# A change to a kernel

A Trainium2 kernel in Tile. Each change is traced through the code before it is run; then its result is given, and at the end why.

## The inputs

From the reference program:

~~~python
D_MODEL = 2048
BATCH = 1
SEQ = 256
DEPTH = 1
CONV_WIDTH = D_MODEL // 2
DW_CONV_SIZE = 31
SG_WIDTH = D_MODEL // 2
SG_CHUNK = 128
SG_GROUPS = 8
SG_GROUP_DIM = SG_WIDTH // SG_GROUPS
N_HEADS = D_MODEL // 128
N_KV_GROUPS = 4
HEADS_PER_GROUP = N_HEADS // N_KV_GROUPS
HEAD_DIM = D_MODEL // 32
CMP_BLOCK = 32
CMP_STRIDE = 16
CMP_HIDDEN = 4 * HEAD_DIM
SLC_BLOCK = 64
SLC_TOP_N = 16
WINDOW = 512
NSA_Q_BLOCK = 64
D_FF = 5632
FFN_CONV_SIZE = 3
A_IN = 2 * CONV_WIDTH
B_IN = 2 * SG_WIDTH
Q_IN = N_HEADS * HEAD_DIM
KV_IN = 6 * N_KV_GROUPS * HEAD_DIM
NSA_GATE_IN = 3 * N_HEADS
MERGE_IN = 3 * D_MODEL
N_IN = A_IN + B_IN + Q_IN + KV_IN + NSA_GATE_IN + MERGE_IN
EPS = 1e-6
NEG = -1e30
FORCE = 1e4
kernel_name = "hybrid_conformer_gmlp_nsa_block"
~~~

The reference program's inputs, by name, type and shape:

~~~text
x: float32 [1, 256, 2048]
norm_mix_pre: float32 [1, 2048]
norm_mix_post: float32 [1, 2048]
norm_ffn_pre: float32 [1, 2048]
norm_ffn_post: float32 [1, 2048]
w_in: float32 [1, 2048, 12848]
conv_a_w: float32 [1, 31, 1024]
conv_a_b: float32 [1, 1024]
ln_a_g: float32 [1, 1024]
ln_a_b: float32 [1, 1024]
w_a_out: float32 [1, 1024, 2048]
ln_b_g: float32 [1, 1024]
ln_b_b: float32 [1, 1024]
sg_w: float32 [1, 8, 128, 128]
sg_b: float32 [1, 8, 128]
w_b_out: float32 [1, 1024, 2048]
cmp_pe_k: float32 [1, 32, 64]
cmp_w1_k: float32 [1, 32, 64, 256]
cmp_w2_k: float32 [1, 256, 64]
cmp_pe_v: float32 [1, 32, 64]
cmp_w1_v: float32 [1, 32, 64, 256]
cmp_w2_v: float32 [1, 256, 64]
w_c_out: float32 [1, 1024, 2048]
w_o: float32 [1, 2048, 2048]
w_up: float32 [1, 2048, 11264]
ffn_conv_w: float32 [1, 3, 11264]
ffn_conv_b: float32 [1, 11264]
w_down: float32 [1, 5632, 2048]
~~~

## The kernel

This version passes the check below. Parts that the changes do not touch are left out, as marked.

~~~python
from collections import deque
from contextlib import ExitStack
import concourse.bass as bass
import concourse.tile as tile
from concourse import mybir
from concourse._compat import with_exitstack
F32 = mybir.dt.float32
R = mybir.dt.float32r
AF = mybir.ActivationFunctionType
ALU = mybir.AluOpType
AX = mybir.AxisListType
PSUM = bass.MemoryType.PSUM
D = 2048
T = 256
KT = 16
FF = 5632
NFT = FF // 128
EPS = 1e-6
EARLY = [(0, 1), (2, 3), (4, 5), (6, 7), (8, 9), (11, 12), (13, 14), (15, 16), (17, 18), (19, 20)]
PLAIN = [*range(22, 33), 10, 21, *range(33, NFT)]
MADE = [(0, 2), (0, 4), (0, 6), (0, 8), (1, 1), (1, 3), (1, 5), (1, 7)]
BA, BB, BC, BG = 2100, 2200, 2200, 2500
PR = 1000
NW0, _ = 9, 6
S1, S2, S3 = 6, 12, 14
TINY = 1e-30
NEG = -1e30
C_NMP, C_NFP, C_CW, C_CB, C_LG, C_LB, C_PK, C_PV, C_FW, C_FB = 0, 16, 32, 280, 288, 296, 304, 320, 336, 600
N_FP = 688
K_MK, K_CA, K_C1, K_BM, K_KM, K_RJ, K_ID, K_END = 0, 256, 288, 320, 448, 512, 516, 644
@with_exitstack
def block(ctx: ExitStack, tc: tile.TileContext, x, xf, fp, cst, rows, sgw, w1, w2, wf_a, wt_bv, wf_bu, wf_c,
          wt_vs, wf_q, wt_g, wt_p, wt_o, wf_up, wt_dn, wt_dq, out):
    nc = tc.nc
    V, S, PE, G = nc.vector, nc.scalar, nc.tensor, nc.gpsimd
    PZ = ctx.enter_context(tc.tile_pool(name="pz", bufs=1))
    P0 = ctx.enter_context(tc.tile_pool(name="p0", bufs=1))
    PS = ctx.enter_context(tc.tile_pool(name="ps", bufs=4, space=PSUM))
    marks = set()
    PB = {}
    def banks(single, double):
        if PB:
            PB["ctx"].close()
        PB["ctx"] = ctx.enter_context(ExitStack())
        PB["pool"] = PB["ctx"].enter_context(tc.tile_pool(name=f"pb{single}{len(marks)}", bufs=single, space=PSUM))
        PB["double"] = double
    def bank(shape, name):
        return PB["pool"].tile(shape, F32, tag="bg", name=name)
    def two_banks(shape, name):
        return PB["pool"].tile(shape, F32, tag="bg2", bufs=PB["double"], name=name)
    def row(i0, n):
        return bass.AP(tensor=rows.tensor, offset=rows.offset + i0, ap=[[0, 128], [1, n]])
    bg = deque()
    debt = [0.0]
    def pump(ns):
        debt[0] = min(debt[0], 0.0) + ns if not bg else debt[0] + ns
        while bg and debt[0] > 0:
            try:
                debt[0] -= next(bg[0])
            except StopIteration:
                bg.popleft()
    uid = [0]
    behind = []
    def fetch(src, n):
        uid[0] += 1
        raw = P0.tile([128, 1024], F32, tag="wraw", bufs=5, name=f"wraw{uid[0]}")
        fetched[0] = nc.sync.dma_start(raw[:, :n], src).ins
        return raw
    fetched = [None]
    def split2(raw):
        hi = P0.tile([128, 1024], R, tag="whi", bufs=4, name="s" + raw.name)
        lo = P0.tile([128, 1024], R, tag="wlo", bufs=4, name="r" + raw.name)
        for c in (slice(0, 512), slice(512, 1024)):
            with chained():
                a = S.activation(hi[:, c], raw[:, c], AF.Copy)
                v = V.tensor_sub(lo[:, c], raw[:, c], hi[:, c].bitcast(F32))
            chain[:] = [a.ins, v.ins]
        return hi, lo
    chain = []
    def chained():
        order = ExitStack()
        for ins in chain:
            order.enter_context(tc.issue_after(ins))
        return order
    def piece(src, n, into=None):
# ... lines 86 to 89 left out
        else:
            hi = P0.tile([128, 1024], R, tag="whi", bufs=4, name=f"whi{uid[0]}")
            lo = P0.tile([128, 1024], R, tag="wlo", bufs=4, name=f"wlo{uid[0]}")
# ... lines 93 to 101 left out
    def granule(src):
        return [piece(src[:, a:a + 1024], 1024) for a in (0, 1024)]
    def ftile(src, mov):
        hs = granule(src)
        ps = PS.tile([128, 2, T], F32, tag="acc", name=f"ps{uid[0]}")
        mm_f(ps, hs, mov)
        return ps
    def mm_f(ps, ws, mov):
        for run in lumps(ps, ws, mov):
            run()
    def lumps(ps, ws, mov, t=None):
        ts = slice(0, T) if t is None else slice(t * 128, t * 128 + 128)
        n = 8 * len(ws)
        m = 8 if n > 8 else 7
        def h(ks):
            for k in ks:
                c = (k % 8) * 128
                ins = PE.matmul(ps[:, :, ts], lhsT=ws[k // 8][0][:, c:c + 128], rhs=mov[:, k, :, ts],
                                start=(k == 0 and not t), stop=(k == n - 1), skip_group_check=t is not None).ins
            return ins
        def l(ks):
            for k in ks:
                c = (k % 8) * 128
                ins = PE.matmul(ps[:, 1, ts], lhsT=ws[k // 8][1][:, c:c + 128], rhs=mov[:, k, 0, ts], start=False,
                                stop=False, skip_group_check=True).ins
            return ins
        return [lambda: h(range(m)), lambda: l(range(n)), lambda: h(range(m, n))]
    pe_last = [None]
    def in_line(work, *args):
        with tc.issue_after(pe_last[0]):
            pe_last[0] = work(*args)
    def mm_t(ps, xh, xl, hi, lo, first, last):
        PE.matmul(ps, lhsT=xh, rhs=hi, start=first, stop=False)
        PE.matmul(ps, lhsT=xh, rhs=lo, start=False, stop=False)
        return PE.matmul(ps, lhsT=xl, rhs=hi, start=False, stop=last).ins
    def until(name):
        while name not in marks:
            try:
                debt[0] -= next(bg[0])
            except StopIteration:
                bg.popleft()
    def mark(name):
        marks.add(name)
        yield 0
    T1 = {}
    def fsum(ps, dst, scale=1.0, rb=None):
        t1 = T1["pool"].tile([128, T], F32, tag="q", bufs=T1["bufs"], name=f"t1_{uid[0]}")
        with tc.high_priority(offset=int(PR)):
            S.activation(t1, ps[:, 1], AF.Copy)
            V.tensor_add(t1 if rb is not None else dst, ps[:, 0], t1)
            if rb is not None:
                V.scalar_tensor_tensor(dst, t1, scale, rb, op0=ALU.mult, op1=ALU.mult)
    act_last = [None]
    def rsqrt(pool, var, n, nm):
        if n == T:
            y, t = q1("rsy" + nm), q1("rst" + nm)
        else:
            y = pool.tile([128, n], F32, tag=f"rs_y{n}", bufs=2, name="rsy" + nm)
            t = pool.tile([128, n], F32, tag=f"rs_t{n}", bufs=2, name="rst" + nm)
        act_last[0] = S.activation(y, var, AF.Sqrt).ins
        V.reciprocal(y, y)
        V.tensor_mul(t, y, y)
        V.scalar_tensor_tensor(t, t, -0.5, var, op0=ALU.mult, op1=ALU.mult)
        V.scalar_tensor_tensor(y, t, 1.5, y, op0=ALU.add, op1=ALU.mult)
        return y
    PZ.tile([128, 112], F32, name="fill")
    fps = PZ.tile([128, N_FP], F32, name="fps")
    idn = P0.tile([128, 128], F32, name="idn")
    P1c = ExitStack()
    P1 = P1c.enter_context(tc.tile_pool(name="p1", bufs=1))
    T1["pool"], T1["bufs"] = P1, 12
    def q1(name, shape=(128, T)):
        return P1.tile(list(shape), F32, tag="q", bufs=12, name=name)
    def s16(pool, shape, dt, name):
        return pool.tile(shape, dt, tag="s16", bufs=1 if pool is P0 else 3, name=name)
    def s8(shape, dt, name):
        return P1.tile(shape, dt, tag="s8", bufs=4, name=name)
    xt = s16(P1, [128, KT, T], F32, "xt")
    raws = []
    def xin(a, b, queue=nc.sync):
        with ExitStack() as after:
            if a >= 4:
                after.enter_context(tc.issue_after(fetched[0]))
            fetched[0] = queue.dma_start(xt[:, a:b], xf[:, a:b]).ins
    xin(0, 1, S)
    S.dma_start(fps[:, 0:C_CW], fp[:, 0:C_CW])
    xin(1, 2, S)
    raws.append(fetch(wt_bv[0, :, 0:512], 512))
    nc.sync.dma_start(raws[0][:, 512:], wt_bv[0, :, 512:])
    raws.append(fetch(wt_bv[1], 1024))
    for k in range(2, 5):
        if k % 2 == 0:
            xin(k, k + 2)
        raws.append(fetch(wt_bv[k], 1024))
    warm = PZ.tile([128, 1], F32, name="warm")
    G.memset(warm, 1.0)
# ... lines 198 to 200 left out
    wz = P1.tile([128, 512], mybir.dt.bfloat16, tag="q", bufs=12, name="wz")
    G.memset(wz, 1.0)
    wp0 = PS.tile([128, 512], F32, tag="acc", name="warm0")
    for i in range(int(NW0)):
        PE.matmul(wp0, lhsT=wz[:, 0:128], rhs=wz, start=True, stop=True)
    cs = P1.tile([128, K_END - 128], F32, name="cs")
    ones = P1.tile([128, 128], F32, name="ones")
    G.memset(ones, 1.0 / 1024)
    def diag(r, nm):
        dg = q1(f"dg{nm}", (128, 128)) if nm[0] == "h" else small(f"dg{nm}", (128, 128))
        return dg, V.tensor_scalar(dg, ident, r, None, op0=ALU.mult).ins
    def norm1(parts, nm, n=1):
        v = PZ.tile([128, n], F32, tag=f"ssv{n}", bufs=4, name="ssv" + nm)
        V.reduce_sum(v, parts, axis=AX.X)
        variance[0] = V.tensor_scalar(v, v, 1.0 / D, EPS, op0=ALU.mult, op1=ALU.add).ins
        return rsqrt(PZ, v, n, nm)
    variance = [None]
    junk = P0.tile([128, 512], mybir.dt.bfloat16, name="junk")
    hT = P0.tile([128, KT, 2, T], R, tag="hT", name="hT")
    def enter(k):
        w = fps[:, C_NMP + k:C_NMP + k + 1]
        with chained():
            a = S.activation(hT[:, k, 0], xt[:, k], AF.Copy, scale=w)
            v = V.scalar_tensor_tensor(hT[:, k, 1], xt[:, k], w, hT[:, k, 0].bitcast(F32), op0=ALU.mult,
                                       op1=ALU.subtract)
        chain[:] = [a.ins, v.ins]
    sq = s8([128, 4, T], F32, "sq")
    def square(k):
        i = k % 3 + 1 if k else 0
        with chained():
            a = S.activation(sq[:, i], xt[:, k], AF.Square)
            if k:
                v = V.tensor_add(sq[:, 0], sq[:, 0], sq[:, i])
                chain[:] = [a.ins, v.ins]
# ... lines 235 to 237 left out
    rh = PZ.tile([128, 2], F32, name="rh")
# ... lines 239 to 258 left out
    def rms_sum():
        ssp = bank([128, 2], "ssp")
        for t in range(2):
            in_line(lambda: PE.matmul(ssp[:, t:t + 1], lhsT=sq[:, 0, t * 128:t * 128 + 128], rhs=ones[:, 0:1],
                                      start=True, stop=True).ins)
        with tc.high_priority(offset=int(PR)):
            v = PZ.tile([128, 2], F32, tag="ssv2", bufs=4, name="ssvx")
            V.tensor_scalar(v, ssp, 1024.0 / D, EPS, op0=ALU.mult, op1=ALU.add)
            r0 = rsqrt(PZ, v, 2, "x")
            V.tensor_scalar(rh, r0, 0.5, None, op0=ALU.mult)
            return r0, [diag(r0[:, t:t + 1], f"h{t}")[0] for t in range(2)]
    def rms_all(dgs):
        rbp = bank([128, T], "rbp")
        for t in range(2):
            in_line(lambda: PE.matmul(rbp[:, t * 128:t * 128 + 128], lhsT=ones, rhs=dgs[t], start=True, stop=True).ins)
        with tc.high_priority(offset=int(PR)):
            S.activation(rb, rbp, AF.Copy, scale=1024.0)
    parts = []
    for k in range(2):
        enter(k)
        parts.append(split2(raws[k]))
    pv = {(cb, t): PS.tile([128, 512], F32, tag="acc", name=f"pv{cb}_{t}") for cb in range(2) for t in range(2)}
    tss = [slice(t * 128, t * 128 + 128) for t in range(2)]
    for k in range(KT):
# ... lines 283 to 302 left out
        if n < KT:
            if n >= 5:
                if n in (6, 8, 10):
                    xin(*{6: (6, 8), 8: (8, 12), 10: (12, 16)}[n])
                raws.append(fetch(wt_bv[n], 1024))
            enter(n)
            parts.append(split2(raws[n]))
            with tc.issue_after(fetched[0]):
                if n == 5:
# ... lines 312 to 320 left out
    def gelus(cb):
        for t in range(2):
            with tc.high_priority(offset=int(PR)):
                S.activation(vb[:, t, cb * 512:cb * 512 + 512], pv[cb, t], AF.Gelu, scale=r0[:, t:t + 1])
# ... lines 325 to 332 left out
    def lnb_gen():
        mv = P1.tile([128, 2, 2], F32, name="mv")
        st = P1.tile([128, 2, 2, 6], F32, name="bst")
# ... lines 336 to 340 left out
        var = P1.tile([128, 2], F32, name="bvar")
# ... lines 342 to 344 left out
        for t in range(2):
            V.tensor_scalar(vb[:, t], vb[:, t], mv[:, t, 0:1], r[:, t:t + 1], op0=ALU.subtract, op1=ALU.mult)
            yield 600
            for c in range(2):
# ... lines 349 to 353 left out
                yield 600
    bg.append(lnb_gen())
    bg.append(mark("vb"))
    G.memset(hb[:, :, 0:30], 0.0)
    At = s16(P1, [128, 8, 2, T], R, "At")
    def conv_gen(i):
        js = (2 * i, 2 * i + 1)
        def w(j, k):
            return fps[:, C_CW + j * 31 + k:C_CW + j * 31 + k + 1]
        for j in js:
            S.activation(ca[:, j], hb[:, j, 30:286], AF.Identity, bias=fps[:, C_CB + j:C_CB + j + 1],
                         scale=w(j, 30))
        for k in range(30):
            for j in js:
                V.scalar_tensor_tensor(ca[:, j], hb[:, j, k:k + T], w(j, k), ca[:, j], op0=ALU.mult,
                                       op1=ALU.add)
                yield 400
    def lna_gen():
        def total(acc, nm):
            ps = bank([128, T], "lnp" + nm)
            PE.matmul(ps, lhsT=ones, rhs=acc, start=True, stop=True)
            return ps
# ... lines 376 to 411 left out
    BUDGET = BA
    for j in range(8):
# ... lines 414 to 422 left out
        if j % 2:
            bg.append(conv_gen(j // 2))
        pump(BUDGET)
    bg.append(lna_gen())
    bg.append(mark("A"))
    BUDGET = BB
    ub = s8([128, 8, T], F32, "ub")
    Bt_box = {}
    def sg_gen(gi):
        ps = bank([128, 2, 128], f"psg{gi}")
        for t in range(2):
            PE.matmul(ps[:, t], lhsT=vb[:, t, gi * 128:gi * 128 + 128], rhs=rsg[:, 0, gi], start=True, stop=True)
        f = q1(f"sgf{gi}", (128, 2, 128))
        V.tensor_add(f, ps, rsg[:, 1, gi][:, None, :].to_broadcast([128, 2, 128]))
        u = ub[:, gi]
        V.tensor_mul(u, u, f.rearrange("p a t -> p (a t)"))
        yield 740
        Bt = Bt_box["t"]
        S.activation(Bt[:, gi, 0], u, AF.Copy)
        V.tensor_sub(Bt[:, gi, 1], u, Bt[:, gi, 0].bitcast(F32))
        yield 350
    Bt_box["t"] = s16(P1, [128, 8, 2, T], R, "Bt")
# ... lines 445 to 455 left out
    BUDGET = BC
# ... lines 457 to 461 left out
    kcb = P1.tile([128, 2, 32], F32, name="kcb")
    vbd = P1.tile([128, 2, 4, 128], F32, name="vbd")
# ... lines 464 to 470 left out
    def cmp_prep(kv):
# ... lines 472 to 474 left out
        for c in range(4):
            tmp = q1(f"bt{kv}{c}", (128, 4, 4, 16))
            G.memset(tmp[:, :, :, 15], 0.0)
            for i in range(4):
                jj = 4 * c + i
                V.tensor_scalar(tmp[:, i, :, 0:15], kd_t[:, kv, :, 2 * jj:2 * jj + 225:16], pe[:, jj:jj + 1], None,
                                op0=ALU.add)
                yield 150
            tf = tmp.rearrange("p i g n -> p i (g n)")
            S.activation(bk[:, 4 * c:4 * c + 4, 0], tf, AF.Copy)
            V.tensor_sub(bk[:, 4 * c:4 * c + 4, 1], tf, bk[:, 4 * c:4 * c + 4, 0].bitcast(F32))
            yield 350
    def cmp_gen(kv):
# ... lines 488 to 508 left out
        hid = P1.tile([128, 2, 64], F32, tag="hid", bufs=2, name=f"hid{kv}")
        for h in range(2):
            th = P1.tile([128, 64], F32, tag="hth", bufs=2, name=f"hth{kv}{h}")
# ... lines 512 to 536 left out
    sel = P1.tile([128, 64], F32, name="sel")
    with tc.issue_after(fetched[0]):
        V.tensor_add(sel, idn[:, 0:64], idn[:, 64:128])
    for kv in range(2):
        bg.append(cmp_prep(kv))
        bg.append(cmp_gen(kv))
    kkv = s8([128, 2, 1024], F32, "kkv")
    kk = kkv[:, 0].rearrange("p (g b t) -> p g b t", g=2, b=2)
# ... lines 545 to 549 left out
    gsg = P1.tile([128, 2, 48], F32, name="gsg")
    pvs = [[PS.tile([128, 304 if b == 0 else 256], F32, tag="acc", name=f"pvs{t}{b}") for b in range(2)]
           for t in range(2)]
    for b, (w, each, a0) in enumerate(((304, 3, 0), (256, 4, KT * 304))):
        for k0 in range(0, KT, each):
            ks = range(k0, min(k0 + each, KT))
            hi, lo = piece(wt_vs[:, a0 + k0 * w:a0 + (ks[-1] + 1) * w], len(ks) * w)
            for i, k in enumerate(ks):
                c = slice(i * w, i * w + w)
                for t in range(2):
                    ts = slice(t * 128, t * 128 + 128)
                    mm_t(pvs[t][b], hT[:, k, 0, ts], hT[:, k, 1, ts], hi[:, c], lo[:, c], k == 0, k == KT - 1)
            pump(BUDGET * len(ks) * w / 2240)
        for t in range(2):
            with tc.high_priority(offset=int(PR)):
# ... lines 565 to 568 left out
    V.tensor_scalar(gsgf, gsgf, 1.0, 0.5, op0=ALU.add, op1=ALU.mult)
# ... lines 570 to 575 left out
    def cmp_attn(qt):
# ... lines 577 to 583 left out
        m = P1.tile([128, 16], F32, tag="cm", name=f"cm{qt}")
        def bc(a):
            return a[:, None, :].to_broadcast([128, 16, 16])
        def bi(a):
            return a[:, :, None].to_broadcast([128, 16, 16])
        V.tensor_add(e, psf, bc(cs[:, K_CA + qt * 16:K_CA + qt * 16 + 16]))
        V.reduce_max(m, e, axis=AX.X)
# ... lines 591 to 595 left out
        V.reduce_sum(m, e, axis=AX.X)
        V.tensor_scalar(m, m, TINY, None, op0=ALU.max)
# ... lines 598 to 609 left out
    def in_turns(work):
        last = None
        for out, lhsT, rhs, start, stop in work:
            with ExitStack() as order:
                if last is not None:
                    order.enter_context(tc.issue_after(last))
                last = PE.matmul(out, lhsT=lhsT, rhs=rhs, start=start, stop=stop, skip_group_check=True).ins
    half = [slice(0, 64), slice(64, 128)]
    class Unit:
        def __init__(self, qt, gg, br):
            self.at = qt, gg, br
            self.nm = f"{qt}{gg}{br}"
        def scores(self):
# ... lines 623 to 629 left out
            m = self.m = P1.tile([128, 2, 8], F32, tag="am", bufs=2, name="am" + self.nm)
# ... lines 631 to 687 left out
    def attn():
        units = [Unit(qt, gg, br) for qt in range(2) for gg in range(2) for br in range(2)]
        yield from units[0].scores()
        for n, u in enumerate(units):
            if n + 1 < len(units):
                yield from units[n + 1].scores()
            yield from u.weights()
            if u.at[2] == 0:
                O = bank([128, 4, 128], "O" + u.nm)
            yield from u.values(O)
    for qt in range(2):
        bg.append(cmp_attn(qt))
    def alloc_C():
        Ct_box["t"] = s16(P1, [128, 8, 2, T], R, "Ct")
        Ct_box["ep"] = s16(P1, [128, 2, 2, 4, T], F32, "ep")
        banks(2, 1)
        yield 0
    def single():
        banks(4, 0)
        yield 0
    bg.append(alloc_C())
    bg.append(attn())
    bg.append(single())
    bg.append(mark("C"))
    BUDGET = BG
    mac = s16(P0, [128, 2, D], F32, "mac")
    mix = {}
    made = tc.dram_tile([len(MADE), 128, 2560], F32, name="made")
    def weight_sums():
        for n, (p, j) in enumerate(MADE):
            b, a, tt = (P1.tile([128, 1024], F32, tag=tag, name=f"{tag}{n}") for tag in ("sb", "sa", "st"))
            for x in (b, a):
                V.tensor_copy(x[:, 0:1], now[0][:, 0:1].bitcast(F32))
            G.dma_start(b, wt_dq[p, j][:, 0:1024])
            G.dma_start(a, wt_dq[p, j][:, 1024:])
            L, U = slice(0, 512), slice(512, 1024)
            yield
            V.tensor_sub(tt[:, L], b[:, L], a[:, U])
            yield
            V.tensor_sub(a[:, U], a[:, U], a[:, L])
            G.dma_start(made[n, :, 0:1024], a)
            yield
            V.tensor_sub(tt[:, U], b[:, L], a[:, U])
            G.dma_start(made[n, :, 1024:2048], tt)
            yield
            V.tensor_sub(b[:, U], b[:, U], tt[:, U])
            G.dma_start(made[n, :, 2048:], b[:, U])
            yield
            yield
    making, now = weight_sums(), [None]
    def branch(bi, act_of):
        for cb in range(4):
            pg = [PS.tile([128, 512], F32, tag="acc", name=f"pg{bi}{cb}{t}") for t in range(2)]
            for q in range(4):
                hs = granule(wt_g[(bi * 4 + cb) * 4 + q])
                for k in range(4 * q, 4 * q + 4):
                    hi, lo = hs[(k % 4) // 2]
                    c = slice((k % 2) * 512, (k % 2) * 512 + 512)
                    for t in range(2):
                        ts = slice(t * 128, t * 128 + 128)
                        mm_t(pg[t], hT[:, k, 0, ts], hT[:, k, 1, ts], hi[:, c], lo[:, c], k == 0, k == KT - 1)
                now[0] = hs[1][1]
                next(making, None)
                if q < 3:
                    pump(BUDGET)
            tgs = {}
            for t in range(2):
                for a in range(2):
                    tgs[t, a] = q1(f"mg{bi}{cb}{t}{a}")
                    with tc.high_priority(offset=int(PR)):
                        S.activation(tgs[t, a], pg[t][:, a * 256:a * 256 + 256], AF.Tanh, scale=rh[:, t:t + 1])
            marks.add("gates")
            pump(BUDGET)
            py = [PS.tile([128, 512], F32, tag="acc", name=f"py{bi}{cb}{t}") for t in range(2)]
            for q in range(2):
                hs = granule(wt_p[(bi * 4 + cb) * 2 + q])
                if cb == 0 and q == 0:
                    until("BAC"[bi])
                    if bi == 2:
                        mix["h"] = s16(P1, [128, KT, T], R, "mh")
                        mix["l"] = s16(P1, [128, KT, T], R, "ml")
                act = act_of()
                for k in range(4 * q, 4 * q + 4):
                    hi, lo = hs[(k % 4) // 2]
                    c = slice((k % 2) * 512, (k % 2) * 512 + 512)
                    for t in range(2):
                        ts = slice(t * 128, t * 128 + 128)
                        mm_t(py[t], act[:, k, 0, ts], act[:, k, 1, ts], hi[:, c], lo[:, c], k == 0, k == 7)
                now[0] = hs[1][1]
                next(making, None)
                if q == 0:
                    pump(BUDGET)
            for t in range(2):
                for a in range(2):
                    cc = slice(cb * 512 + a * 256, cb * 512 + a * 256 + 256)
                    y = mac[:, t, cc] if bi == 0 else tgs[t, a]
                    with tc.high_priority(offset=int(PR)):
                        V.scalar_tensor_tensor(y, tgs[t, a], 1.0, py[t][:, a * 256:a * 256 + 256], op0=ALU.add,
                                               op1=ALU.mult)
                        if bi:
                            V.tensor_add(mac[:, t, cc], mac[:, t, cc], y)
            if bi == 2:
                bg.append(mix_gen(cb))
            pump(BUDGET)
    def mix_gen(cb):
        for k in range(4 * cb, 4 * cb + 4):
            pt = bank([128, T], f"pm{k}")
            for t in range(2):
                PE.transpose(pt[:, t * 128:t * 128 + 128], mac[:, t, k * 128:k * 128 + 128], ident)
            S.activation(mix["h"][:, k], pt, AF.Copy, scale=0.5)
            V.scalar_tensor_tensor(mix["l"][:, k], pt, 0.5, mix["h"][:, k].bitcast(F32), op0=ALU.mult,
                                   op1=ALU.subtract)
            yield 500
    branch(0, lambda: Bt_box["t"])
    branch(1, lambda: At)
    until("A")
    branch(2, lambda: Ct_box["t"])
    mh, ml = mix["h"], mix["l"]
    x2 = s16(P1, [128, 2, D], F32, "x2")
    for t in range(2):
        G.dma_start(x2[:, t], x[t])
    rw = s8([128, D], F32, "rnmp")
    G.dma_start(rw, row(0, D))
    y1 = s16(P0, [128, 2, D], F32, "y1")
    ss1 = [PZ.tile([128, 4], F32, tag="ss4", bufs=3, name=f"ss1{t}") for t in range(2)]
    ss2 = PZ.tile([128, 2, 4], F32, tag="ss8", name="ss2")
    po = {}
    def wo(cb, p):
        return wt_o[cb * 4 + p // 2][:, (p % 2) * 1024:(p % 2) * 1024 + 1024]
    def mm_o(cb, t, p, hl, halves=(0, 1)):
        if p == 0 and 0 in halves:
            po[cb, t] = PS.tile([128, 512], F32, tag="acc", name=f"po{cb}_{t}")
        ts = slice(t * 128, t * 128 + 128)
        for i in halves:
            k = 2 * p + i
            last = mm_t(po[cb, t], mh[:, k, ts], ml[:, k, ts], hl[0][:, i * 512:i * 512 + 512],
                        hl[1][:, i * 512:i * 512 + 512], k == 0, k == KT - 1)
        return last
    def done_o(cb, t):
        cc = slice(cb * 512, cb * 512 + 512)
        S.activation(junk, po[cb, t], AF.Square, accum_out=ss1[t][:, cb:cb + 1])
        if cb < 3:
            V.tensor_mul(y1[:, t, cc], po[cb, t], rw[:, cc])
            return
        assert t == 0
        with tc.high_priority():
            r1 = norm1(ss1[t], f"o{t}")
            V.tensor_mul(y1[:, t, cc], po[cb, t], rw[:, cc])
            for c in range(4):
                cc = slice(c * 512, c * 512 + 512)
                V.scalar_tensor_tensor(y1[:, t, cc], y1[:, t, cc], r1, x2[:, t, cc], op0=ALU.mult, op1=ALU.add)
    seq = {}
    def fixed(eng, op, *args, **kw):
        with ExitStack() as order:
            order.enter_context(tc.high_priority())
            for ins in seq.get(eng, ()):
                order.enter_context(tc.issue_after(ins))
            seq[eng] = [op(*args, **kw).ins]
    def order_of(last):
        seq[V] = seq[S] = list(last)
    def enter2(t, k):
        pt = bank([128, 128], f"ptf{t}{k}")
        ts = slice(t * 128, t * 128 + 128)
        tr = PE.transpose(pt, y1[:, t, k * 128:k * 128 + 128], ident)
        w = fps[:, C_NFP + k:C_NFP + k + 1]
        if t == 0 and k < 14:
            order_of(order2)
        fixed(S, S.activation, h2[:, k, 0, ts], pt, AF.Copy, scale=w)
        fixed(V, V.scalar_tensor_tensor, h2[:, k, 1, ts], pt, w, h2[:, k, 0, ts].bitcast(F32), op0=ALU.mult,
              op1=ALU.subtract)
        order2[:] = seq[S] + seq[V]
        return tr.ins
    order2 = []
    HELD = [(2, 5), (2, 6), (2, 7)] + [(3, p) for p in range(8)]
# ... lines 862 to 872 left out
    h2k = P0.tile([128, 4, 2, 1024], R, tag="hT", name="h2k")
# ... lines 874 to 876 left out
    for (cb, p), dst in zip(HELD, into):
        held.append(piece(wo(cb, p), 1024, None if dst is None else [dst]))
        mm_o(cb, 0, p, held[-1])
        if p == 7:
# ... lines 881 to 883 left out
    for n, (cb, p) in enumerate(HELD):
        for i in range(2):
# ... lines 886 to 889 left out
            if (n, i) == (3, 1):
                h2 = P0.tile([128, KT, 2, T], R, tag="hT", name="h2T")
            k = 2 * n + i - 7
            if k == 14:
                order_of(order2)
                fixed(S, S.activation, junk, po[3, 1], AF.Square, accum_out=ss1[1][:, 3:4])
            for k in ([k] if 0 <= k < 14 else [14, 15] if k == 14 else []):
                in_line(enter2, 0, k)
                if k % 4 == 3:
                    up = wf_up[k // 8][:, k // 4 % 2 * 1024:k // 4 % 2 * 1024 + 1024]
                    if k < 15:
                        behind.append(tuple(order2))
                        ws2[k // 8].append(piece(up, 1024))
                    else:
                        raw = fetch(up, 1024)
        if p == 7 and cb == 2:
            done_o(cb, 1)
    pu2 = [PS.tile([128, 2, T], F32, tag="acc", name=f"pu{f}") for f in range(2)]
    def up_hi(f, ks, t):
        ts = slice(t * 128, t * 128 + 128)
        for k in ks:
            ins = PE.matmul(pu2[f][:, :, ts], lhsT=ws2[f][k // 8][0][:, k % 8 * 128:k % 8 * 128 + 128],
                            rhs=h2[:, k, :, ts], start=(k == 0 and t == 0), stop=(k == KT - 1 and t == 1),
                            skip_group_check=True).ins
        return ins
    def up_lo(f, ks):
        for k in ks:
            ins = PE.matmul(pu2[f][:, 1], lhsT=ws2[f][k // 8][1][:, k % 8 * 128:k % 8 * 128 + 128],
                            rhs=h2[:, k, 0], start=False, stop=False, skip_group_check=True).ins
        return ins
    def residual(c):
        cc = slice(c * 512, c * 512 + 512)
        fixed(V, V.scalar_tensor_tensor, y1[:, 1, cc], y1[:, 1, cc], r1, x2[:, 1, cc], op0=ALU.mult, op1=ALU.add)
    v1 = PZ.tile([128, 1], F32, tag="ssv1", bufs=4, name="ssvo1")
    r1 = PZ.tile([128, 1], F32, tag="rs_y1", bufs=2, name="rsyo1")
    t1 = PZ.tile([128, 1], F32, tag="rs_t1", bufs=2, name="rsto1")
    fixed(V, V.reduce_sum, v1, ss1[1], axis=AX.X)
    fixed(V, V.tensor_scalar, v1, v1, 1.0 / D, EPS, op0=ALU.mult, op1=ALU.add)
    fixed(S, S.activation, r1, v1, AF.Sqrt)
    hi, lo = (P0.tile([128, 1024], R, tag=tag, bufs=4, name=tag + "last") for tag in ("whi", "wlo"))
    fixed(S, S.activation, hi, raw, AF.Copy)
    ws2[1].append((hi, lo))
    fixed(V, V.reciprocal, r1, r1)
    fixed(V, V.tensor_mul, t1, r1, r1)
    fixed(V, V.scalar_tensor_tensor, t1, t1, -0.5, v1, op0=ALU.mult, op1=ALU.mult)
    fixed(V, V.scalar_tensor_tensor, r1, t1, 1.5, r1, op0=ALU.add, op1=ALU.mult)
    quarter = [range(4 * c, 4 * c + 4) for c in range(4)]
    in_line(up_hi, 0, range(KT), 0)
    in_line(up_hi, 1, range(12), 0)
    for c in range(4):
# ... lines 940 to 944 left out
        if c == 0:
            residual(2)
            fixed(V, V.tensor_mul, y1[:, 1, 1536:], po[3, 1], rw[:, 1536:])
            in_line(up_hi, 1, range(12, KT), 0)
        elif c == 1:
            residual(3)
            fixed(V, V.tensor_sub, lo, raw, hi.bitcast(F32))
        if c:
            for f in range(2):
# ... lines 954 to 959 left out
    P2 = ctx.enter_context(tc.tile_pool(name="p2", bufs=1))
    P2b_ctx = ExitStack()
    sums_of = [P2.tile([128, 2, 5, 3, 128], R, name="se")]
    gh = [P2.tile([128, 11, T], R, tag="gh", bufs=4, name=f"gh{i}") for i in range(4)]
    gl = [P2.tile([128, 11, T], R, tag="gl", bufs=4, name=f"gl{i}") for i in range(4)]
    P2b = P2b_ctx.enter_context(tc.tile_pool(name="p2b", bufs=1))
    T1["pool"], T1["bufs"] = P2b, 2
    rb2 = P2b.tile([128, T], F32, name="rb2")
    def small(name, shape=(128, T), dt=F32):
        return P2b.tile(list(shape), dt, tag="fa", bufs=5, name=name)
# ... lines 970 to 973 left out
    for i in range(2):
        hi, lo = (P0.tile([128, 1024], R, tag=tag, bufs=4, name=f"{tag}f2{i}") for tag in ("whi", "wlo"))
        fixed(S, S.activation, hi, raw[i], AF.Copy)
        fixed(V, V.tensor_sub, lo, raw[i], hi.bitcast(F32))
        hs.append((hi, lo))
    with ExitStack() as order:
        order.enter_context(tc.high_priority())
# ... lines 981 to 993 left out
    for t in range(2):
        G.dma_start(kept_y[:, t], y1[:, t])
    sums_of.append(s16(P0, [128, 2, 5, 3, 128], R, "se2"))
    def sums_at(j):
        return sums_of[j // 5][:, 0, j % 5], sums_of[j // 5][:, 1, j % 5]
    pu2.append(PS.tile([128, 2, T], F32, tag="acc", name="pu2"))
    for run in lumps(pu2[2], hs, h2):
# ... lines 1001 to 1008 left out
    def g2(k, ts):
        return gh[k // 11][:, k % 11, ts], gl[k // 11][:, k % 11, ts]
    def loose(eng, op, *args, **kw):
        return op(*args, **kw)
    def sums(st, a0, a1, k0, dst, do=loose):
        h, l = g2(k0, H2)
        do(V, V.tensor_add, st[:, 1], a0[:, H2], a1[:, H2])
        do(V, V.tensor_sub, st[:, 2], st[:, 1], a0[:, H1])
        do(V, V.tensor_sub, st[:, 3], a1[:, H1], st[:, 2])
        do(S, S.activation, dst[0], st[:, 1:4], AF.Copy)
        do(V, V.tensor_sub, st[:, 0], a0[:, H1], a0[:, H2])
        do(S, S.activation, h, st[:, 0], AF.Copy)
        do(V, V.tensor_sub, dst[1], st[:, 1:4], dst[0].bitcast(F32))
        do(V, V.tensor_sub, l, st[:, 0], h.bitcast(F32))
    for i in range(NFT):
        acc = []
        for v in range(2):
            f = 2 * i + v
            with tc.issue_after(pe_last[0]):
                pu = pu2[f] if f < 3 else ftile(wf_up[f], h2)
            s = P2b.tile([128, T], F32, tag="fs", bufs=2, name=f"fs{f}")
            fsum(pu, s, rb=rb2)
            a = small(f"fa{f}")
            w = [fps[:, C_FW + f * 3 + k:C_FW + f * 3 + k + 1] for k in range(3)]
            S.activation(a, s, AF.Identity, bias=fps[:, C_FB + f:C_FB + f + 1], scale=w[2])
            V.scalar_tensor_tensor(a[:, 1:T], s[:, 0:T - 1], w[1], a[:, 1:T], op0=ALU.mult, op1=ALU.add)
            V.scalar_tensor_tensor(a[:, 2:T], s[:, 0:T - 2], w[0], a[:, 2:T], op0=ALU.mult, op1=ALU.add)
            acc.append(a)
        S.activation(acc[0], acc[0], AF.Silu)
        V.tensor_mul(acc[0], acc[0], acc[1])
        ts = H1 if i in [k for k, _ in EARLY] else slice(0, T)
        h, l = g2(i, ts)
        S.activation(h, acc[0][:, ts], AF.Copy)
        V.tensor_sub(l, acc[0][:, ts], h.bitcast(F32))
        for j, (k0, k1) in enumerate(EARLY):
            if i == k0:
                first = acc[0]
            elif i == k1:
                st = P2b.tile([128, 4, 128], F32, tag="st", name=f"st{j}")
                sums(st, first, acc[0], k0, sums_at(j))
    P2b_ctx.close()
    P2c = ctx.enter_context(tc.tile_pool(name="p2c", bufs=1))
    fin = P0.tile([128, 7168], F32, tag="hT", name="fin")
    res = fin[:, 0:4096].rearrange("p (t n) -> p t n", t=2)
    gain = fin[:, 4096:5120]
    turn = [0]
    def scratch():
        turn[0] ^= 1
        return fin[:, 5120 + 1024 * turn[0]:6144 + 1024 * turn[0]]
    ss3 = PZ.tile([128, 2, 8], F32, name="ss3")
    G.memset(ss3, 0.0)
    nc.sync.dma_start(gain, row(2048, 1024))
    order_of(())
    def high(hi, x):
        fixed(S, S.activation, hi, x, AF.Copy)
    def rest(lo, x, hi):
        fixed(V, V.tensor_sub, lo, x, hi.bitcast(F32))
    def weights(src, into=None):
        raw = fetch(src, 1024)
        hi, lo = (into[:, 0], into[:, 1]) if into is not None else ring(raw.name)
        high(hi, raw)
        rest(lo, raw, hi)
        return hi, lo
    def ring(name):
        return [P0.tile([128, 1024], R, tag=tag, bufs=4, name=f"{tag}{name}") for tag in ("whi", "wlo")]
    class Pair:
        def __init__(self, p):
            self.p = p
            main = [PS.tile([128, 512], F32, tag="acc", name=f"pd{p}a{i}") for i in range(4)]
            side = [bank([128, 512], f"pd{p}b{i}") for i in range(4)]
            if not p:
                main, side = side, main
            self.c = [main[0:2], main[2:4]]
            self.p1, self.p5, self.p6, self.p7 = side
            self.begun, self.left = set(), {}
        def mm(self, bank, a, w, last=False):
            first = id(bank) not in self.begun
            self.begun.add(id(bank))
            for j, (x, y) in enumerate(((0, 0), (0, 1), (1, 0))):
                ins = PE.matmul(bank, lhsT=a[x], rhs=w[y], start=first and j == 0, stop=last and j == 2).ins
            return ins
        def plain(self, i):
            hi, lo = weights(wt_dn[self.p, i])
            for n in range(2):
                c = slice(n * 512, n * 512 + 512)
                for t in range(2):
                    in_line(self.mm, self.c[t][n], g2(PLAIN[i], (H1, H2)[t]), (hi[:, c], lo[:, c]),
                            self.p == 0 and i == len(PLAIN) - 1)
        def quad(self, j):
            k0, k1 = EARLY[j]
            last = j == len(EARLY) - 1
            if (self.p, j) in MADE:
                return self.made(j)
            b, a = (fetch(wt_dq[self.p, j][:, x:x + 1024], 1024) for x in (0, 1024))
            L, U = slice(0, 512), slice(512, 1024)
            nm = f"q{self.p}_{j}"
            tt = scratch()
            (hb, lb), (ha, la), (ht, lt) = (ring(nm + x) for x in "bat")
            h4, l4 = (P2c.tile([128, 512], R, tag=tag, name=f"{tag}{nm}") for tag in ("h4", "l4"))
            high(hb, b)
            fixed(V, V.tensor_sub, tt[:, L], b[:, L], a[:, U])
            fixed(V, V.tensor_sub, a[:, U], a[:, U], a[:, L])
            high(ha, a)
            rest(lb, b, hb)
            fixed(V, V.tensor_sub, tt[:, U], b[:, L], a[:, U])
            high(ht, tt)
            rest(la, a, ha)
            fixed(V, V.tensor_sub, b[:, U], b[:, U], tt[:, U])
            high(h4[:, L], b[:, U])
            rest(lt, tt, ht)
            rest(l4[:, L], b[:, U], h4[:, L])
            self.seven(j, (hb, lb), (ha, la), (ht, lt), (h4, l4))
        def made(self, j):
            m = made[MADE.index((self.p, j))]
            b, a, t = (weights(x) for x in (wt_dq[self.p, j][:, 0:1024], m[:, 0:1024], m[:, 1024:2048]))
            raw = fetch(m[:, 2048:], 512)
            h4, l4 = (P2c.tile([128, 512], R, tag=tag, name=f"{tag}m{self.p}_{j}") for tag in ("h4", "l4"))
            high(h4, raw[:, 0:512])
            rest(l4, raw[:, 0:512], h4)
            self.seven(j, b, a, t, (h4, l4))
        def seven(self, j, b, a, t, f):
            k0, k1 = EARLY[j]
            last = j == len(EARLY) - 1
            L, U = slice(0, 512), slice(512, 1024)
            sh, sl = sums_at(j)
            s1, s2, s4 = ((sh[:, i], sl[:, i]) for i in range(3))
            for bank_, act, (h, l), c in (
                    (self.c[0][1], s4, b, L), (self.c[0][0], g2(k1, H1), b, U),
                    (self.p1, g2(k0, H1), a, L), (self.p5, s1, a, U),
                    (self.p7, g2(k0, H2), t, L), (self.p6, s2, t, U),
                    (self.c[1][0], g2(k1, H2), f, L)):
                side = any(bank_ is x for x in (self.p1, self.p5, self.p6, self.p7))
                in_line(self.mm, bank_, act, (h[:, c], l[:, c]), last and side)
        def at(self, t, n):
            x = (2 * self.p + n) * 512
            return res[:, t, x:x + 512]
        def combine(self):
            fixed(S, S.activation, self.at(0, 0), self.p1, AF.Copy)
            fixed(V, V.tensor_add, self.at(1, 0), self.p6, self.at(0, 0))
            fixed(V, V.tensor_add, self.at(0, 1), self.p5, self.at(1, 0))
            fixed(V, V.tensor_add, self.at(1, 1), self.p7, self.at(0, 1))
            fixed(V, V.tensor_add, self.at(1, 0), self.p7, self.at(1, 0))
        def result(self, t, n, do):
            r, col = self.at(t, n), 2 * self.p + n
            do(V, V.tensor_add, r, self.c[t][n], r)
            do(S, S.activation, junk, r, AF.Square, accum_out=ss3[:, t, col:col + 1])
        def result2(self, t, n):
            r, col, ps = self.at(t, n), 2 * self.p + n, self.c[t][n]
            a, b = slice(0, 256), slice(256, 512)
            V.tensor_add(r[:, a], ps[:, a], r[:, a])
            S.activation(junk[:, a], r[:, a], AF.Square, accum_out=ss3[:, t, col:col + 1])
            V.tensor_add(r[:, b], ps[:, b], r[:, b])
            V.scalar_tensor_tensor(junk[:, b], r[:, b], 1.0, r[:, b], op0=ALU.mult, op1=ALU.mult,
                                   accum_out=ss3[:, t, col + 1:col + 2])
        def weigh(self, t, n, do=loose):
            do(V, V.tensor_mul, self.at(t, n), self.at(t, n), gain[:, n * 512:n * 512 + 512])
    NP, NQ, KEEP = len(PLAIN), len(EARLY), 6
    first, second = Pair(0), None
    i = 0
    for j in range(NQ):
        while i < 3 + (NP - 6) * j // (NQ - 1):
            first.plain(i)
            i += 1
        first.quad(j)
    for i in range(i, NP):
        first.plain(i)
    first.combine()
    second = Pair(1)
    kept = []
    i = 0
    for j in range(NQ):
        while i < 3 + (NP - KEEP - 3) * j // (NQ - 1):
            second.plain(i)
            if i == 2:
                for t in range(2):
                    for n in range(2):
                        first.result(t, n, fixed)
            elif 3 <= i < 7:
                first.weigh((i - 3) // 2, (i - 3) % 2, fixed)
            elif i == 9:
                nc.sync.dma_start(gain, row(3072, 1024))
            i += 1
        second.quad(j)
        if j == len(EARLY) - 1:
            yb = s16(P0, [128, 2, D], F32, "yb")
            for t in range(2):
                G.dma_start(yb[:, t], kept_y[:, t])
        for x in range(0 if j < NQ - 5 else 1 if j < NQ - 1 else KEEP - 4):
            k = NP - KEEP + len(kept)
            into = None
            if j < NQ - 1:
                kt = P2.tile([128, 11, T], R, tag=("gh", "gl")[j % 2], bufs=4, name=f"kept{k}")
                into = kt[:, 0:8].rearrange("p (a b) c -> p a (b c)", a=2)
            kept.append((PLAIN[k], weights(wt_dn[1, k], into)))
    assert i == NP - KEEP and len(kept) == KEEP
    second.combine()
    for t in range(2):
        for n in range(2):
            c = slice(n * 512, n * 512 + 512)
            for k, (hi, lo) in kept:
                in_line(second.mm, second.c[t][n], g2(k, (H1, H2)[t]), (hi[:, c], lo[:, c]), k == PLAIN[-1])
            if n:
                S.activation(warm, ss3[:, 0, 2:3], AF.Sqrt)
            if t and n:
                second.result2(t, n)
            else:
                second.result(t, n, loose)
            if not n:
                second.weigh(t, n)
        r3 = norm1(ss3[:, t], f"d{t}")
        with tc.issue_after(variance[0]):
            second.weigh(t, 1)
        for c in range(4):
            for x, w in ((c * 512, 512),) if c < 3 or t == 0 else ((1536, 256), (1792, 256)):
                cc = slice(x, x + w)
                V.scalar_tensor_tensor(res[:, t, cc], res[:, t, cc], r3, yb[:, t, cc], op0=ALU.mult, op1=ALU.add)
                nc.sync.dma_start(out[t, :, cc], res[:, t, cc])
def _layout(inp):
    import numpy as np
# ... lines 1228 to 1231 left out
    def feat(w, cols):
        k = w.shape[0] // 128
        w = w[:, cols].reshape(k, 128, -1, 128)
        return c(w.transpose(2, 1, 0, 3)).reshape(w.shape[2], 128, k * 128)
    def tok(w, cols):
        k = w.shape[0] // 512
        w = w[:, cols].reshape(k, 4, 128, -1, 512)
        return c(w.transpose(3, 0, 2, 1, 4)).reshape(w.shape[3] * k, 128, 2048)
    def pm(a, n):
        a = a.reshape(-1, n, 128)
        return a.transpose(2, 1, 0).reshape(128, -1)
    ar = np.arange
    a_cols = np.concatenate([np.concatenate([ar(128) + 128 * i, ar(128) + 1024 + 128 * i]) for i in range(8)])
    q_cols = np.concatenate([4096 + ar(64) + 64 * (4 * (2 * gg + r) + j)
                             for gg in range(2) for j in range(4) for r in range(2)])
    kv = 5120
    c_cols = np.concatenate([kv + ar(256), kv + 256 + ar(256), kv + 512 + ar(256), kv + 1024 + ar(256)])
    n_cols = 6656 + (ar(16)[None, :] * 3 + ar(3)[:, None]).reshape(-1)
    vs_cols = np.concatenate([kv + 768 + ar(256), n_cols, kv + 1280 + ar(256)])
    wt_vs = w_in[:, vs_cols].reshape(16, 128, 560).transpose(1, 0, 2)
    wt_vs = np.concatenate([wt_vs[:, :, 0:304].reshape(128, -1), wt_vs[:, :, 304:].reshape(128, -1)], axis=1)
    up_cols = np.concatenate([np.concatenate([ar(128) + 128 * i, FF + ar(128) + 128 * i]) for i in range(NFT)])
    c_rows = q_cols - 4096
    wt_p = np.concatenate([tok(w, slice(None)) for w in
                           (g["w_b_out"][0], g["w_a_out"][0], g["w_c_out"][0][c_rows])])
    m0 = 6704
    g_cols = np.concatenate([m0 + 2048 + ar(2048), m0 + ar(2048), m0 + 4096 + ar(2048)])
    def halves(a):
        a = a.reshape(16, 2, 64, *a.shape[2:])
        return c(a.swapaxes(0, 1).swapaxes(1, 2)).reshape(128, 16, *a.shape[3:])
    w1 = np.stack([halves(g["cmp_w1_k"][0]), halves(g["cmp_w1_v"][0])])
    w1 = w1.reshape(2, 128, 4096)
    w2 = np.stack([g["cmp_w2_k"][0], g["cmp_w2_v"][0]]).reshape(2, 2, 128, 64)
    w2 = w2.transpose(2, 0, 1, 3)
    w2 = np.concatenate([w2, w2], axis=3)
    def paired(a):
        return a[..., up_cols]
    fp = np.concatenate([
        pm(g["norm_mix_pre"][0], 16), pm(g["norm_ffn_pre"][0], 16), pm(g["conv_a_w"][0], 8),
        pm(g["conv_a_b"][0], 8), pm(g["ln_a_g"][0], 8), pm(g["ln_a_b"][0], 8),
        halves(g["cmp_pe_k"][0]), halves(g["cmp_pe_v"][0]),
        pm(paired(g["ffn_conv_w"][0]), 2 * NFT), pm(paired(g["ffn_conv_b"][0]), 2 * NFT)], axis=1)
    rows = np.concatenate([g["norm_mix_post"][0], g["norm_ffn_post"][0], g["ln_b_g"][0], g["ln_b_b"][0],
                           g["sg_b"][0].reshape(-1)])
    dn = g["w_down"][0].reshape(NFT, 128, 2, 2, 512).transpose(2, 0, 3, 1, 4)
    plain = c(dn[:, PLAIN].transpose(0, 1, 3, 2, 4)).reshape(2, len(PLAIN), 128, 1024)
    k0, k1 = [k for k, _ in EARLY], [k for _, k in EARLY]
    quads = np.concatenate([dn[:, k1, 1], dn[:, k1, 0], dn[:, k0, 0], dn[:, k0, 1]], axis=3)
    cst = np.zeros((128, K_END), f32)
    p = ar(128)
    cst[:, K_ID:K_ID + 128] = np.eye(128)
    cst[:, K_MK + 128:K_MK + 256] = np.where(p[None, :] <= p[:, None], 0.0, NEG)
    n = ar(16)
    for qt in range(2):
        ok = (16 * n[None, :] + 31 <= qt * 128 + p[:, None]) & (n[None, :] < 15)
        cst[:, K_CA + 16 * qt:K_CA + 16 * qt + 16] = np.where(ok, 0.0, NEG)
        cst[:, K_C1 + 16 * qt:K_C1 + 16 * qt + 16] = ok
    pj, pr = p // 32, (p // 16) % 2
    cst[:, K_BM:K_BM + 128] = np.where(pr[:, None] == (p // 64)[None, :], 0.5, 0.0)
    cst[:, K_RJ:K_RJ + 4] = pj[:, None] == ar(4)[None, :]
    cst[:, K_KM:K_KM + 64] = np.where((p // 64)[:, None] == ((ar(64) // 16) % 2)[None, :], 0.5, 0.0)
    return {
        "x": c(g["x"].reshape(2, 128, D)), "xf": c(g["x"].reshape(T, KT, 128).transpose(2, 1, 0)), "fp": c(fp), "cst": cst, "rows": c(rows),
        "sgw": c(g["sg_w"][0].transpose(2, 0, 1)), "w1": w1, "w2": w2,
        "wf_a": feat(w_in, a_cols), "wt_bv": c(w_in[:, 3072:4096].reshape(KT, 128, 1024)), "wf_bu": feat(w_in, slice(2048, 3072)),
        "wf_c": feat(w_in, c_cols), "wt_vs": wt_vs, "wf_q": feat(w_in, q_cols), "wt_g": tok(w_in, g_cols),
        "wt_p": wt_p, "wt_o": tok(g["w_o"][0], slice(None)), "wf_up": feat(g["w_up"][0], up_cols),
        "wt_dn": plain, "wt_dq": quads,
    }
def kernel(**inputs):
    import numpy as np
    import concourse.bacc as bacc
    from concourse.bass_utils import run_bass_kernel_spmd
    lay = _layout(inputs)
    nc = bacc.Bacc("TRN2", target_bir_lowering=False, num_devices=1, dynamic_dma_scratch_size=2048)
    arrays, args = {}, []
    for name, a in lay.items():
        arrays[f"in_{name}_dram"] = a
        args.append(nc.dram_tensor(f"in_{name}_dram", a.shape, mybir.dt.from_np(a.dtype), kind="ExternalInput").ap())
    args.append(nc.dram_tensor("out_0_dram", (2, 128, D), F32, kind="ExternalOutput").ap())
    with tile.TileContext(nc, schedule_with_timeline_sim=True) as tc:
        block(tc, *args)
# ... lines 1314 to 1316 left out
~~~

## The check

Each version is built for the chip and then run in the instruction-level simulator with its race detector on. The run must end, and the outputs must be finite and agree with the reference within bounds. A version can fail by a data race, a semaphore race, a deadlock, NaN or inf, wrong values, a read of memory that it has not written, or a refusal by the build. The simulator fills memory that was never written with NaN and refuses most reads of bytes that still belong to an earlier tile. Tile gives a tile its slot at its first write; tiles of one tag take their slots in the order in which the code first writes them, while other ready work may be reordered; a deadlock over slots is found when the kernel is built.

## Change 1, to the kernel above

~~~diff
--- before.py
+++ after.py
@@ -17,8 +17,9 @@
 NFT = FF // 128
 EPS = 1e-6
 EARLY = [(0, 1), (2, 3), (4, 5), (6, 7), (8, 9), (11, 12), (13, 14), (15, 16), (17, 18), (19, 20)]
-PLAIN = [*range(22, 33), 10, 21, *range(33, NFT)]
-MADE = [(0, 2), (0, 4), (0, 6), (0, 8), (1, 1), (1, 3), (1, 5), (1, 7)]
+LATE = [(22, 23), (24, 25), (26, 27)]
+PLAIN = [*range(28, 33), 10, 21, *range(33, NFT)]
+MADE = [(0, 2), (0, 4), (0, 6), (0, 8), (0, 10), (0, 11), (0, 12), (1, 1), (1, 3), (1, 5), (1, 7), (1, 9), (1, 10), (1, 11)]
 BA, BB, BC, BG = 2100, 2200, 2200, 2500
 PR = 1000
 NW0, _ = 9, 6
@@ -733,7 +734,6 @@
             V.tensor_sub(b[:, U], b[:, U], tt[:, U])
             G.dma_start(made[n, :, 2048:], b[:, U])
             yield
-            yield
     making, now = weight_sums(), [None]
     def branch(bi, act_of):
         for cb in range(4):
@@ -802,6 +802,8 @@
     branch(1, lambda: At)
     until("A")
     branch(2, lambda: Ct_box["t"])
+    for _ in making:
+        pass
     mh, ml = mix["h"], mix["l"]
     x2 = s16(P1, [128, 2, D], F32, "x2")
     for t in range(2):
@@ -1048,6 +1050,8 @@
                 sums(st, first, acc[0], k0, sums_at(j))
     P2b_ctx.close()
     P2c = ctx.enter_context(tc.tile_pool(name="p2c", bufs=1))
+    sums_of.append(P2c.tile([128, 2, len(LATE), 3, 128], R, name="sl"))
+    PAIRS = EARLY + LATE
     fin = P0.tile([128, 7168], F32, tag="hT", name="fin")
     res = fin[:, 0:4096].rearrange("p (t n) -> p t n", t=2)
     gain = fin[:, 4096:5120]
@@ -1095,8 +1099,8 @@
                     in_line(self.mm, self.c[t][n], g2(PLAIN[i], (H1, H2)[t]), (hi[:, c], lo[:, c]),
                             self.p == 0 and i == len(PLAIN) - 1)
         def quad(self, j):
-            k0, k1 = EARLY[j]
-            last = j == len(EARLY) - 1
+            k0, k1 = PAIRS[j]
+            last = j == len(PAIRS) - 1
             if (self.p, j) in MADE:
                 return self.made(j)
             b, a = (fetch(wt_dq[self.p, j][:, x:x + 1024], 1024) for x in (0, 1024))
@@ -1127,8 +1131,8 @@
             rest(l4, raw[:, 0:512], h4)
             self.seven(j, b, a, t, (h4, l4))
         def seven(self, j, b, a, t, f):
-            k0, k1 = EARLY[j]
-            last = j == len(EARLY) - 1
+            k0, k1 = PAIRS[j]
+            last = j == len(PAIRS) - 1
             L, U = slice(0, 512), slice(512, 1024)
             sh, sl = sums_at(j)
             s1, s2, s4 = ((sh[:, i], sl[:, i]) for i in range(3))
@@ -1162,13 +1166,22 @@
                                    accum_out=ss3[:, t, col + 1:col + 2])
         def weigh(self, t, n, do=loose):
             do(V, V.tensor_mul, self.at(t, n), self.at(t, n), gain[:, n * 512:n * 512 + 512])
-    NP, NQ, KEEP = len(PLAIN), len(EARLY), 6
+    def late(j):
+        k0, k1 = LATE[j]
+        tmp = scratch()
+        a = tmp[:, 0:512].rearrange("p (k t) -> p k t", k=2)
+        gi, gk = divmod(k0, 11)
+        fixed(V, V.tensor_add, a, gh[gi][:, gk:gk + 2].bitcast(F32), gl[gi][:, gk:gk + 2].bitcast(F32))
+        sums(tmp[:, 512:].rearrange("p (s t) -> p s t", s=4), a[:, 0], a[:, 1], k0, sums_at(len(EARLY) + j), fixed)
+    NP, NQ, KEEP = len(PLAIN), len(PAIRS), 6
     first, second = Pair(0), None
     i = 0
     for j in range(NQ):
         while i < 3 + (NP - 6) * j // (NQ - 1):
             first.plain(i)
             i += 1
+        if 2 <= j < 2 + len(LATE):
+            late(j - 2)
         first.quad(j)
     for i in range(i, NP):
         first.plain(i)
@@ -1189,7 +1202,7 @@
                 nc.sync.dma_start(gain, row(3072, 1024))
             i += 1
         second.quad(j)
-        if j == len(EARLY) - 1:
+        if j == len(PAIRS) - 1:
             yb = s16(P0, [128, 2, D], F32, "yb")
             for t in range(2):
                 G.dma_start(yb[:, t], kept_y[:, t])
@@ -1275,7 +1288,7 @@
                            g["sg_b"][0].reshape(-1)])
     dn = g["w_down"][0].reshape(NFT, 128, 2, 2, 512).transpose(2, 0, 3, 1, 4)
     plain = c(dn[:, PLAIN].transpose(0, 1, 3, 2, 4)).reshape(2, len(PLAIN), 128, 1024)
-    k0, k1 = [k for k, _ in EARLY], [k for _, k in EARLY]
+    k0, k1 = [k for k, _ in EARLY + LATE], [k for _, k in EARLY + LATE]
     quads = np.concatenate([dn[:, k1, 1], dn[:, k1, 0], dn[:, k0, 0], dn[:, k0, 1]], axis=3)
     cst = np.zeros((128, K_END), f32)
     p = ar(128)
~~~

### Trace

1. Hunks in order.
 - Constants: `LATE` is new with three pairs, `PLAIN` loses 22..27, and `MADE` grows from 8 to 14 entries.
 - `weight_sums`: one bare `yield` per entry goes.
 - After `branch(2, ...)`: the generator is drained.
 - After `P2c` opens: a third `sums_of` tile "sl" of [128, 2, 3, 3, 128] R, and `PAIRS`.
 - `quad` and `seven` index `PAIRS`.
 - `late(j)` is new. It uses `scratch()`, gh/gl and `sums(..., fixed)`, and runs before `first.quad(j)` for j = 2, 3, 4.
 - `NQ` becomes 13, and the yb load moves to the last of `PAIRS`.
 - `_layout`: `quads` takes 13 pairs.

2. Counts. `PLAIN` is 28..32 (indices 0-4), 10 (5), 21 (6), 33..43 (7-17), so NP = 18. `PAIRS` covers 0-9, 11-20 and 22-27. The union is all 44 tiles, each once. `wt_dn` takes its length from `PLAIN`, and `wt_dq` becomes [2, 13, 128, 2048], so index (1, 12) exists.

3. Loop of Pair 0. The limit is 3 + 12*j//12 = 3 + j: 3 at j=0, 9 at j=6, 15 at j=12. Then plain 15..17 follow, and i = 17 = `len(PLAIN) - 1` carries the stop on the c banks. The side banks stop at j = 12 through `last = j == len(PAIRS) - 1`. `combine` reads them after that. Starts and stops are paired.

4. Loop of Pair 1. The limit is 3 + 9*j//12: 3 at j=0, 9 at j=8 and j=9, 10 at j=10, 12 at j=12. The assertion `i == NP - KEEP` needs 12, which holds. Kept tiles: one each at j = 8, 9, 10, 11, then two at j = 12, so six. Their k are `PLAIN[12..17]` = 38..43, with the stop at `PLAIN[-1]` = 43. The events at i = 2, 3..6 and 9 all still occur, so the second `gain` load is issued, after the weighs that use the first.

5. Could the kept tiles deadlock over the gh/gl slots? The four slots of each tag hold tiles 0 (k 0-10), 1 (11-21), 2 (22-32) and 3 (33-43). The old order put 22..32 first so that slot 2 was freed early, and now tile 2 is read until quad 12.
 At j=8 the tag is gh. Plain 0..8 have been issued, including index 5 (k=10), and quads 0..4 cover k 0..9, so gh[0] has no reader left in later code.
 At j=9 the tag is gl, and gl[0] is likewise free.
 At j=10 gh[1] is needed: quads 5..9 cover 11..20, and index 6 (k=21) went out by j=6. At j=11 gl[1] is free the same way.
 The writes are in the `fixed` chains of ScalarE and VectorE, and for their slots they wait on matmuls earlier in the code whose weights come earlier in those chains. There is no cycle.

6. `late` indices. k0 = 22, 24, 26 gives gi = 2 and gk = 0, 2, 4, so `gk:gk + 2` stays inside the 11. The add has operands [128, 2, 256] fp32 in SBUF and output `a` of the same shape over 512 columns of scratch. `tmp[:, 512:]` is [128, 4, 128], matching `st`. Both halves fit the 1024 columns of one turn.

7. Does `late` read data that was written? In the FFN loop `ts = H1 if i in [k for k, _ in EARLY]`. Tiles 22..27 are not in EARLY, so all T columns of h and l are written. gh + gl restores the value to split precision. `sums` then overwrites only `g2(k0, H2)` with a0[H1] - a0[H2], the form `seven` expects under `self.p7, g2(k0, H2)`. The add finishes reading before that, because h depends on `st`. No plain step reads 22..27 any more, so nobody needs the old H2. The first late quad is j=10, and late calls sit at j=2..4, so the writers precede the readers.

8. `sums_at(10 + j)` gives `sums_of[2]` at index 0, 1, 2. The list is se, se2, sl by then, so index 2 is "sl". The slice [128, 3, 128] matches `st[:, 1:4]`. The operands are R written by an activation and a subtraction, as for the early sums.

9. Scratch reuse: late(1) and non-made quad(3) take alternating halves of `fin`. Any return to a half is an overlap of the same tile, which Tile orders. In the chains, late's V and S ops alternate as V adds, S dst[0], V st[0], S h, V dst[1], V l; each waits only on earlier ones.

10. yb takes the single P0 "s16" slot of se2. Its last readers are quads 9 of both pairs, and the load is now coded after quad 12. It closes there.

11. Making schedule. Calls to `next(making, None)`: 3 branches * 4 * (4 + 2) = 72. Yields: 14 * 5 = 70. The generator finishes inside the branches and the drain does nothing. Without the spare yield, the next entry's `tensor_copy` into "sb" meets the slot whose `made[n, :, 2048:]` store may be in flight. Each tag has one slot, so the first write waits for the release. The store waits on an earlier subtraction, so VectorE may stall but not for ever. `now[0]` is read in the call right after it is set.

12. Readers of `made`: entries (0, 10..12) and (1, 9..11) are indexed through `MADE.index`, and the DRAM tile has `len(MADE)` rows. The stores and later sync loads are on one DRAM tile, so Tile places the wait.

13. Space in the last phase, bytes per partition.
 P0: idn 512, wraw 20480, whi 16384, wlo 16384, junk 1024, hT 32768, s16 16384; sum 103936.
 P2: se 15360, gh 45056, gl 45056; sum 105472.
 PZ printed: 448 + 2752 plus small tiles padded to 32, about 3968.
 P2c: sl 9216, h4 and l4 4096; sum 13312.
 Total 226688. The Trainium skill gives 224 KiB active per partition, less the DMA scratch; the code sets that to 2048, leaving about 227,200. Margin: about 500. The old peak with P2b (1024 + 5120 + 2048 + 2048 + 2048 = 12288) was 225664. Growth is 1024 at most. Unprinted persistent tiles could consume that margin, but the printed lines show none.

14. Weighing. Indices, stops, slot releases and the order of H2 overwrites all hold. The riskiest new access is `late` rewriting gh/gl at k0 in place, closed by the removal of 22..27 from `PLAIN` and by late running at j=2..4 before quad 10. The remaining doubt is the margin of about 500 bytes against omitted lines, which would be a build refusal. The forecast is a pass.

Verdict before the run: it passes the check (chance of passing: 82 in 100).

### Result

The version passed the check.

## Why change 1 passed

A near version produced NaN or inf:

~~~text
NonfiniteError: made_3131 has 131072 nan elements, 100%
~~~

From that version to this one:

~~~diff
--- before.py
+++ after.py
@@ -735,5 +735,4 @@
             G.dma_start(made[n, :, 2048:], b[:, U])
             yield
-            yield
     making, now = weight_sums(), [None]
     def branch(bi, act_of):
@@ -804,4 +803,6 @@
     until("A")
     branch(2, lambda: Ct_box["t"])
+    for _ in making:
+        pass
     mh, ml = mix["h"], mix["l"]
     x2 = s16(P1, [128, 2, D], F32, "x2")
~~~

The place most likely to break is the number of steps given to `weight_sums`. It advances only through `next(making, None)`: three branches, four `cb` each, four calls for `q` plus two, so 72 calls. Without the bare `yield` each entry has five yields, so 14 entries need 70 and the 71st call ends the generator. `for _ in making:` then finds nothing left; it would matter only if the count fell short.

The near version kept six yields and had no drain. Then 14 entries need 84 steps, and 72 calls complete exactly entries 0 to 11. Entries 12 and 13, `(1, 10)` and `(1, 11)`, are never stored, yet `(self.p, j) in MADE` sends both quads to `self.made(j)`, which fetches their rows. The message fits: 131072 is 128 × 1024, the size of one fetched piece, and 100% NaN is memory never written. Which of the two rows it names is likely row 12, `(1, 10)`, met first; the message does not say.

The kernel before the change was safe because 8 × 6 = 48 is below 72.

The rule is the code's: a generator's stores exist only for the steps taken. The NaN filling is the checker's. On a chip the same load would take whatever DRAM held (not run).

The trace in hindsight. Step 11 decided it: 72 calls against 70 yields, and the drain idle. It did not say that six yields would leave entries 12 and 13 unwritten, and step 14 named the in-place rewrite by `late` as the riskiest access instead of this margin of two calls. The pass settles, for the build, the margin of about 500 bytes in step 13, which leaned on tiles that are not printed, and the gh/gl slot order of step 5.

To carry over. When a list served by a stepped generator grows, multiply its entries by the yields per entry and compare with the number of `next` calls on the path. Check too that any remainder is drained before the first read of what it writes.
